# A change to a kernel

A Trainium2 kernel in raw Bass. Each change is traced through the code before it is run; then its result is given, and at the end why.

## The inputs

From the reference program:

~~~python
D_MODEL = 1024
BATCH = 1
SEQ = 512
DEPTH = 1
DEC_BATCH = 1
DEC_SEQ = 256
PAST_LEN = 128
MIX_W = D_MODEL
ATT_W = MIX_W // 2
ATT_HEADS = 4
ATT_V_DIM = ATT_W // ATT_HEADS
ATT_QK_DIM = ATT_V_DIM // 2
ROT_DIM = ATT_QK_DIM // 4
ROPE_THETA = 500000.0
Q_BLOCK = 128
M_W = MIX_W - ATT_W
M_HEADS = 4
M_HEAD_DIM = M_W // M_HEADS
M_CHUNK = 128
CONV_K = 5
N_GATES = 4 * M_HEADS
SPLITS = (ATT_W, ATT_W, ATT_W, M_W, M_W, M_W, M_W, N_GATES)
PROJ_W = sum(SPLITS)
SPLIT_AT = tuple(sum(SPLITS[:j + 1]) for j in range(len(SPLITS) - 1))
PEER_HEADS = 8
PEER_QDIM = 256
PEER_HALF = PEER_QDIM // 2
N_KEYS = 128
N_EXPERTS = N_KEYS * N_KEYS
PEER_TOPK = 16
PEER_BLOCK = 128
PLE_DIM = 256
EPS = 1e-6
kernel_name = "hymba_diffattn_mlstm_peer_encoder"
_drawn_inputs = setup_inputs
def setup_inputs(seed: int = 0) -> dict:
    key = jax.random.key(seed)
    ks = jax.random.split(key, 24)
    f32 = jnp.float32
    nrm = lambda k, shape, scale: jax.random.normal(k, shape, f32) * scale
    gain = lambda k, shape: 1.0 + 0.02 * jax.random.normal(k, shape, f32)
    f_bias = jnp.linspace(3.0, 6.0, M_HEADS, dtype=f32)
    zb = jnp.zeros((M_HEADS,), f32)
    gate_off = jnp.stack([zb, f_bias, zb, f_bias])
    gate_bias = (0.1 * jax.random.normal(ks[6], (DEPTH, 4, M_HEADS), f32) + gate_off).reshape(DEPTH, N_GATES)
    return {
        "x_prompt": nrm(ks[0], (BATCH, SEQ, D_MODEL), 1.0),
        "x_sample": nrm(ks[1], (DEC_BATCH, DEC_SEQ, D_MODEL), 1.0),
        "p_prompt": nrm(ks[2], (DEPTH, BATCH, SEQ, PLE_DIM), 1.0),
        "p_sample": nrm(ks[3], (DEPTH, DEC_BATCH, DEC_SEQ, PLE_DIM), 1.0),
        "norm_mix": gain(ks[4], (DEPTH, D_MODEL)),
        "w_in": nrm(ks[5], (DEPTH, D_MODEL, PROJ_W), D_MODEL ** -0.5),
        "gate_bias": gate_bias,
        "conv_qk": nrm(ks[7], (DEPTH, CONV_K, 2 * M_W), CONV_K ** -0.5),
        "lambda_qk": nrm(ks[8], (DEPTH, 4, ATT_QK_DIM), 0.1),
        "attn_gain": gain(ks[9], (DEPTH, ATT_V_DIM)),
        "mlstm_gain": gain(ks[10], (DEPTH, M_W)),
        "w_out": nrm(ks[11], (DEPTH, MIX_W, D_MODEL), MIX_W ** -0.5),
        "norm_ffn": gain(ks[12], (DEPTH, D_MODEL)),
        "peer_wq": nrm(ks[13], (DEPTH, D_MODEL, PEER_HEADS * PEER_QDIM), D_MODEL ** -0.5),
        "peer_subkeys": nrm(ks[14], (DEPTH, PEER_HEADS, 2, N_KEYS, PEER_HALF), PEER_HALF ** -0.5),
        "peer_u": nrm(ks[15], (DEPTH, N_EXPERTS, D_MODEL), D_MODEL ** -0.5),
        "peer_v": nrm(ks[16], (DEPTH, N_EXPERTS, D_MODEL), PEER_HEADS ** -0.5),
        "norm_ple": gain(ks[17], (DEPTH, D_MODEL)),
        "ple_w_gate": nrm(ks[18], (DEPTH, D_MODEL, D_MODEL), D_MODEL ** -0.5),
        "ple_w_proj": nrm(ks[19], (DEPTH, PLE_DIM, D_MODEL), PLE_DIM ** -0.5),
        "norm_final": gain(ks[20], (D_MODEL,)),
    }
def setup_inputs(seed=0):
    import zlib
    import numpy as np
    out = dict(_drawn_inputs(seed))
    spreads = {}
    factors = {'attn_gain': 9.719,
     'mlstm_gain': 8.529,
     'norm_ffn': 9.068,
     'norm_ple': 64.0,
     'norm_final': 8.674}
    for name, (base, spread) in spreads.items():
        noise = np.random.default_rng([zlib.crc32(name.encode()), seed]).standard_normal(out[name].shape)
        drawn = base * np.exp(spread * noise) if base else spread * noise
        out[name] = __import__('jax').numpy.asarray(drawn.astype(out[name].dtype))
    for name, factor in factors.items():
        out[name] = (out[name] * factor).astype(out[name].dtype)
    return out
~~~

## The kernel

This version passes the check below. Parts that the changes do not touch are left out, as marked.

~~~python
from contextlib import ExitStack
import concourse.bass as bass
from concourse import mybir
ALU = mybir.AluOpType
ACT = mybir.ActivationFunctionType
AX = mybir.AxisListType
F32 = mybir.dt.float32
U32 = mybir.dt.uint32
BF16 = mybir.dt.bfloat16
P = 128
D = 1024
DC = D // P
NT = 6
TOK = NT * P
SEQS = [(0, 4), (4, 2)]
H = 4
HALF = 8
QK = 64
NGATE = 16
PH = 8
K16 = 16
NSLOT = PH * K16
EPS = 1e-6
LAM_INIT = 0.2
# ... lines 25 to 41 stand in the diff
        def sb(name, shape, dt=F32):
# ... lines 43 to 49 stand in the diff
            for d in dims:
                n *= d
            assert at + n <= WORDS, (at, dims)
            v = arena[:, at:at + n]
            if len(dims) == 2:
                return v.rearrange("p (a b) -> p a b", a=dims[0])
            if len(dims) == 3:
                return v.rearrange("p (a b c) -> p a b c", a=dims[0], b=dims[1])
            return v
        X = view(0, NT, D)
        HT_AT = NT * D
        hT = view(HT_AT, DC, TOK)
        catT = hT
        W_AT = HT_AT + DC * TOK
        W = view(W_AT, 2, DC, 512)
        FREE = W_AT + 2 * DC * 512
# ... lines 66 to 68 left out
        at = FREE + 2 * H * (516 + 260)
# ... lines 70 to 98 left out
        uf = view(R1, 4, DC * NK)
        ubf = arena[:, R1 + 4 * D:R1 + 6 * D].bitcast(BF16)
        uh = [ubf[:, (2 * i) * D:(2 * i + 1) * D].rearrange("p (c n) -> p c n", c=DC) for i in range(2)]
        ul = [ubf[:, (2 * i + 1) * D:(2 * i + 2) * D].rearrange("p (c n) -> p c n", c=DC) for i in range(2)]
# ... lines 103 to 111 stand in the diff
        onehot = view(S_AT + 4096, NSLOT, K16)
        hn2 = view(S_AT, 2, D)
# ... lines 114 to 134 stand in the diff
        plp = view(O_AT + 1024, 2, 512)
        small = sb("small", [P, 1024])
        spos = [0]
        def tiny(*dims, dt=F32):
# ... lines 139 to 161 left out
        rstd = tiny(NT)
# ... lines 163 to 173 left out
        ars = tiny(NT * H)
        nmax = tiny(2, 2)
# ... lines 176 to 182 stand in the diff
            for d in dims:
# ... lines 184 to 190 stand in the diff
                v = v.rearrange("p (a b) -> p a b", a=dims[0])
# ... lines 192 to 203 stand in the diff
        bestv = peer_tiny(PH, K16)
        bestc = peer_tiny(PH, K16, dt=U32)
        rank_u = peer_tiny(NSLOT, dt=U32)
        rank = peer_tiny(NSLOT)
# ... lines 208 to 217 stand in the diff
        x_ready = [sem(f"x_ready{t}") for t in range(NT)]
        w_ready = [sem(f"w_ready{i}") for i in range(2)]
# ... lines 220 to 223 left out
        mk = sem("mk")
        N = {k: {e: sem(f"{k}_{e}") for e in ("ssq", "var", "rstd", "hn", "trans", "hT")}
# ... lines 226 to 248 left out
        x_split = sem("x_split")
        u_ready = [sem(f"u_ready{i}") for i in range(4)]
        uh_done, u_split = sem("uh_done"), sem("u_split")
        up_done = sem("up_done")
        gelu_done = sem("gelu_done")
        ga_out = [sem("ga_out0"), sem("ga_out1")]
        chosen, tab_trans, tab_done, gate_ready = sem("chosen"), sem("tab_trans"), sem("tab_done"), sem("gate_ready")
# ... lines 256 to 263 stand in the diff
        vl_done = sem("vl_done")
        act_done = sem("act_done")
        dn_done = sem("dn_done")
        add_done = sem("add_done")
# ... lines 268 to 273 left out
        def x_rows(t):
            src = x_a if t < 4 else x_b
            r = (t - seq_of(t)[0]) * P
            return src[r:r + P, :]
# ... lines 278 to 285 stand in the diff
            if not isinstance(value, int):
                eng.sem_inc(held[{nc.vector.engine: "dve", nc.gpsimd.engine: "pool", nc.scalar.engine: "act"}[eng.engine]], 1)
        w_blocks = [w_in[:, c:c + 512] for _, c in BLOCKS]
        w_blocks += [w_out[:, 512 * i:512 * i + 512] for i in range(2)]
# ... lines 290 to 301 left out
        def _(sp):
# ... lines 303 to 306 left out
            sp.dma_start(X[:, 0], x_rows(0)).then_inc(x_ready[0], 16)
            sp.dma_start(wbc, row_of(norm_mix)).then_inc(wbc_ready, 16)
            for t in range(1, NT):
                sp.dma_start(X[:, t], x_rows(t)).then_inc(x_ready[t], 16)
# ... lines 311 to 316 left out
            sp.dma_start(mgain, mlstm_gain).then_inc(consts_ready, 16)
# ... lines 318 to 323 left out
            for t in range(NT):
                sp.dma_start(X[:, t], x_rows(t)).then_inc(x_ready[t], 16)
            sp.wait_ge(att_done, NT * H)
            sp.wait_ge(cat_done, 2 * NT)
            sp.dma_start(wbc2, row_of(norm_ffn)).then_inc(wbc_ready, 16)
            sp.dma_start(subk, subkeysT).then_inc(subk_ready, 16)
# ... lines 330 to 332 left out
            sp.wait_ge(x_split, 2)
            with sp.Fori(0, NK // 4) as i:
# ... lines 335 to 352 stand in the diff
            sp.dma_start(pT[:, :, 512:TOK], pT_b.rearrange("(c p) n -> p c n", p=P)).then_inc(ple_ready, 16)
            sp.dma_start(wp, ple_w_proj.rearrange("(c p) n -> p c n", p=P)).then_inc(ple_ready, 16)
# ... lines 355 to 357 left out
            sp.dma_start(wbc2, row_of(norm_final)).then_inc(wbc_ready, 16)
# ... lines 359 to 366 left out
        def _(pool):
            g = nc.gpsimd
            g.memset(ident[:], 0.0).then_inc(mk, 1)
            g.iota(iota16, pattern=[[1, K16]], base=0, channel_multiplier=0,
                   allow_small_or_imprecise_dtypes=True).then_inc(mk, 1)
# ... lines 372 to 378 stand in the diff
            g.memset(preA[:, :, 514:516], 0.0).then_inc(made, 1)
            g.memset(preB[:, :, 0:2], 0.0).then_inc(made, 1)
# ... lines 381 to 388 stand in the diff
                                base=-row, pattern=[[0, P]], channel_multiplier=1).then_inc(made, 1)
            for h in range(H):
# ... lines 391 to 398 left out
                                        pattern=[[sign, P]], channel_multiplier=-sign).then_inc(w_mask, 1)
            for q in range(2 * PH):
# ... lines 401 to 422 stand in the diff
                for t in range(NT):
                    pe.wait_ge(N[k]["hn"], t + 1)
                    for half in range(2):
                        n = 2 * t + half
                        if n >= 2:
                            pe.wait_ge(N[k]["hT"], n - 1)
                        src = (hn if k == "mix" else hn2)[:, t % 2]
                        for c in range(4):
                            mm = nc.tensor.transpose(ps[:, half, c * P:(c + 1) * P],
                                                     src[:, (4 * half + c) * P:(4 * half + c + 1) * P], ident[:])
                        mm.then_inc(N[k]["trans"], 1)
            def contract(out, lhs, rhs, n=DC):
                for c in range(n):
                    mm = nc.tensor.matmul(out, lhs(c), rhs(c), start=(c == 0), stop=(c == n - 1))
# ... lines 437 to 439 left out
            pe.wait_ge(N["mix"]["hT"], 2 * NT)
            pe.wait_ge(consts_ready, 16 * 6)
            for kind in range(2):
                contract(ps[0:36, 2 + kind, :], lambda c: gw[:, c, kind, :], lambda c: hT[:, c, 0:512])
                contract(ps[0:36, 4 + kind, 0:256], lambda c: gw[:, c, kind, :],
                         lambda c: hT[:, c, 512:TOK]).then_inc(gates_done, 1)
# ... lines 446 to 452 left out
            def qk_transposes(u):
# ... lines 454 to 456 left out
                for c in range(4):
                    mm = nc.tensor.transpose(ps[:, 6 + u % 2, c * P:(c + 1) * P], stg[:, u % 2, c * P:(c + 1) * P], ident[:])
                mm.then_inc(qk_trans, 1)
            for n, (name, _) in enumerate(BLOCKS):
                pe.wait_ge(w_ready[n % 2], 16 * (n // 2 + 1))
                Wn = W[:, n % 2]
                if name in ("mq", "mk"):
                    for f in range(4):
                        for t0, nt in SEQS:
                            bank_free(grp)
                            mm = contract(ps[:, 2 + grp % 4, 0:nt * P], lambda c: Wn[:, c, f * P:(f + 1) * P],
# ... lines 468 to 470 left out
                else:
                    for t in range(NT):
                        bank_free(grp)
                        mm = contract(ps[:, 2 + grp % 4, :], lambda c: hT[:, c, t * P:(t + 1) * P], lambda c: Wn[:, c, :])
# ... lines 475 to 569 left out
            for i in range(2):
                n = NIN + i
                pe.wait_ge(w_ready[n % 2], 16 * (n // 2 + 1))
                for t in range(NT):
# ... lines 574 to 576 left out
                    mm = contract(ps[:, 2 + g % 4, :], lambda c: catT[:, c, t * P:(t + 1) * P], lambda c: W[:, n % 2, c, :])
# ... lines 578 to 581 left out
            for q in range(2 * PH):
# ... lines 583 to 587 left out
                for t0, nt in SEQS:
                    b = 2 + 2 * (q % 2) + (t0 > 0)
                    mm = contract(ps[:, b, 0:nt * P], lambda c: W[:, n % 2, c, (q % 4) * P:(q % 4 + 1) * P],
                                  lambda c: hT[:, c, t0 * P:(t0 + nt) * P])
                mm.then_inc(pq_done, 1)
                def score(q):
# ... lines 594 to 596 left out
                    for t in range(NT):
                        mm = nc.tensor.matmul(ps[:, 6 + t // 4, (t % 4) * P:(t % 4 + 1) * P], qT[:, q % 2, t * P:(t + 1) * P],
                                              subk[:, q, :], start=True, stop=True)
                    mm.then_inc(ps_done, 1)
# ... lines 601 to 603 left out
            pe.sem_inc(up_done, 2)
            pe.sem_inc(g_mm, 2)
            def up(n, k):
                pe.wait_ge(u_split, n + 5)
                pe.wait_ge(gelu_done, n + 1)
                for c in range(DC):
                    for w, x in ((uh, xh), (uh, xl), (ul, xh)):
                        for b in range(2):
                            mm = nc.tensor.matmul(ps[:, 2 * (k % 2) + b, 0:HALF_T], w[k % 2][:, c, :],
                                                  x[:, c, b * HALF_T:(b + 1) * HALF_T],
                                                  start=(c == 0 and w is uh and x is xh),
                                                  stop=(c == DC - 1 and w is ul))
                mm.then_inc(up_done, 1)
            def gate_matrices(n, k):
# ... lines 618 to 630 stand in the diff
            pe.wait_ge(x_split, 2)
# ... lines 632 to 661 stand in the diff
            pe.wait_ge(x_done, 1)
            norm_transposes("ple")
            pe.wait_ge(N["ple"]["hT"], 2 * NT)
# ... lines 665 to 676 left out
        def _(act):
            a = nc.scalar
            def norm(k):
                for t in range(NT):
# ... lines 681 to 685 left out
                    a.activation(j, X[:, t], ACT.Square, accum_out=ssq[:, t:t + 1]).then_inc(N[k]["ssq"], 1)
                act.wait_ge(N[k]["var"], 1)
                a.activation(rstd, var, ACT.Sqrt).then_inc(N[k]["rstd"], 1)
            def norm_copies(k):
                for n in range(2 * NT):
                    t, half = divmod(n, 2)
# ... lines 692 to 696 left out
            def qk_copy(u):
                act.wait_ge(qk_trans, u + 1)
                t, part = u % NT, u // NT
# ... lines 700 to 797 left out
            for t in range(NT):
# ... lines 799 to 802 left out
                for h in range(H):
                    ins = a.activation(catT[:, H + h, t * P:(t + 1) * P], ps[:, 1, h * P:(h + 1) * P], ACT.Copy,
                                       scale=mgain[:, h:h + 1])
                ins.then_inc(cat_done, 1)
# ... lines 807 to 809 left out
            for q in range(2 * PH):
# ... lines 811 to 813 left out
                a.activation(qT[:, q % 2, 0:512], ps[:, 2 + 2 * (q % 2), :], ACT.Copy)
                a.activation(qT[:, q % 2, 512:TOK], ps[:, 3 + 2 * (q % 2), 0:256], ACT.Copy).then_inc(pq_copied, 1)
            act.sem_inc(gelu_done, 2)
# ... lines 817 to 822 stand in the diff
                a.activation(gst_a[:, k % 2].rearrange("p (b n) -> p b n", b=2),
                             ps[:, 2 * (k % 2):2 * (k % 2) + 2, 0:HALF_T], ACT.Gelu).then_inc(gelu_done, 1)
                wait_for(act, gelu_done, n + 3)
                act.dma_start(scr_a[bass.ds(n, 1)].rearrange("o p n -> (o p) n"), gst_a[:, k % 2]).then_inc(ga_out[k % 2], 16)
            def gate_exps(t):
                wait_for(act, best_ready, t + 1)
                a.activation(gate, bestv.rearrange("p a b -> p (a b)"), ACT.Exp).then_inc(gate_e, 1)
            def load_scores(t):
                wait_for(act, chosen, t)
                act.dma_start(now, scr_s[bass.ds(t, 1)].rearrange("o p q n -> (o p) (q n)")).then_inc(now_ready, 16)
            for q in range(2):
# ... lines 834 to 867 stand in the diff
            for g in range(2 * NT):
# ... lines 869 to 875 left out
        def _(dve):
            v = nc.vector
            steps = [0]
            def link(ins):
                steps[0] += 1
                ins.then_inc(dve_step, 1)
                dve.wait_ge(dve_step, steps[0])
            def norm(k, gain, loads):
# ... lines 884 to 886 left out
                dve.wait_ge(N[k]["rstd"], 1)
                dve.wait_ge(wbc_ready, 16 * loads)
                for t in range(NT):
# ... lines 890 to 894 left out
                    v.scalar_tensor_tensor((hn if k == "mix" else hn2)[:, t % 2], X[:, t], rstd[:, t:t + 1], gain,
                                           ALU.mult, ALU.mult).then_inc(y_ready if k == "fin" else N[k]["hn"], 1)
# ... lines 897 to 960 left out
            KSCALE = float(P) ** -0.5
# ... lines 962 to 1024 left out
            for t in range(NT):
                for arr, r in ((att, ars), (mo, mrs)):
                    x = arr[:, t].rearrange("p (h n) -> p h n", h=H)
                    v.tensor_tensor(x, x, r[:, t * H:(t + 1) * H].unsqueeze(2).to_broadcast([P, H, P]),
                                    ALU.mult).then_inc(cnorm, 1)
            for g in range(2 * NT):
# ... lines 1031 to 1034 left out
                v.tensor_tensor(x, ps[:, 2 + g % 4, :], x, ALU.add).then_inc(out_added, 1)
            dve.wait_ge(out_added, 2 * NT)
            norm("ffn", wbc2, 2)
            for q in range(2 * PH):
                dve.wait_ge(ps_done, q + 1)
                if q >= 2:
                    dve.wait_ge(score_out[q % 2], 16 * (q // 2))
                v.tensor_copy(sst[:, q % 2, 0:4], ps[:, 6, :].rearrange("p (t n) -> p t n", t=4))
# ... lines 1043 to 1052 stand in the diff
                    k[0] += 1
                    ins.then_inc(topk_step, 1)
                    wait_for(dve, topk_step, t * TOPK_STEPS + k[0])
                def top16(vals, inds, src):
# ... lines 1057 to 1076 left out
                for shift, half, e in ((True, 0, e1), (False, 1, e2)):
# ... lines 1078 to 1084 left out
                    tlink(v.tensor_tensor(onehot, rank.unsqueeze(2).to_broadcast([P, NSLOT, K16]),
                                          iota16.unsqueeze(1).to_broadcast([P, NSLOT, K16]), ALU.is_equal))
                    yield
                    oh4 = onehot.rearrange("p (h j) r -> p h j r", h=PH)
                    tlink(v.tensor_tensor(oh4, oh4, topf[:, :, half].unsqueeze(2).to_broadcast([P, PH, K16, K16]), ALU.mult))
# ... lines 1090 to 1095 stand in the diff
                wait_for(dve, gate_e, t + 1)
                g3 = gate.rearrange("p (h n) -> p h n", h=PH)
                tlink(v.tensor_reduce(gsum, g3, AX.X, ALU.add))
                tlink(v.reciprocal(gsum, gsum))
# ... lines 1100 to 1192 stand in the diff
                dve.wait_ge(pg_sig, g + 1)
                if g >= 2:
                    dve.wait_ge(pp_used, g - 1)
                link(v.tensor_tensor(plp[:, g % 2], ps[:, 3 + 2 * (g % 2), :], sig[:, g % 2], ALU.mult))
                x = X[:, t, 512 * i:512 * i + 512]
                v.tensor_tensor(x, x, plp[:, g % 2], ALU.add).then_inc(pp_used, 1)
            dve.wait_ge(pp_used, 2 * NT)
            norm("fin", wbc2, 4)
def kernel(**inputs):
# ... lines 1202 to 1204 left out
    def arr(name):
        return np.ascontiguousarray(inputs[name])
# ... lines 1207 to 1211 left out
        for kind in range(2):
# ... lines 1213 to 1215 left out
    half = np.arange(0, 2 * HALF, 2, dtype=np.float32) / np.float32(2 * HALF)
# ... lines 1217 to 1219 left out
    arrays = {
# ... lines 1221 to 1224 left out
        "conv_w": arr("conv_qk")[0].T.reshape(2 * H, P, 5).transpose(1, 0, 2),
        "lambda_qk": arr("lambda_qk")[0], "attn_gain": arr("attn_gain")[0][:, None],
# ... lines 1227 to 1233 stand in the diff
    arrays = {k: np.ascontiguousarray(a) for k, a in arrays.items()}
    nc = bacc.Bacc("TRN2", target_bir_lowering=False, num_devices=1)
    args = [nc.dram_tensor(k, a.shape, mybir.dt.from_np(a.dtype), kind="ExternalInput").ap() for k, a in arrays.items()]
# ... lines 1237 to 1240 left out
~~~

## The check

Each version is built for the chip and then run in the instruction-level simulator with its race detector on. The run must end, and the outputs must be finite and agree with the reference within bounds. A version can fail by a data race, a semaphore race, a deadlock, NaN or inf, wrong values, a read of memory that it has not written, or a refusal by the build. The simulator fills memory that was never written with NaN and refuses most reads of bytes that still belong to an earlier tile.

## Change 1, to the kernel above

~~~diff
--- before.py
+++ after.py
@@ -25,17 +25,22 @@
 NEG = -3.0e38
 NK = 128
 TU = 8
-HALF_T = TOK // 2
+ND = NT - 1
+DTOK = ND * P
+HALF_T = DTOK // 2
+UNITS = P // TU
+RING = 2
+TAIL_ROWS = 6
+NBANK = 5
 GRP = 4
 NGRP = NK // GRP
-U_FIRST = 2
+U_FIRST = 4
 TOPK_STEPS = 48 + 2 + 25 + 10 + 1 + 2
-TABLE_STEPS = 5
 BLOCKS = [("mq", 1536), ("mk", 2048), ("mv", 2560), ("mo", 3072), ("aq", 0), ("ak", 512), ("av", 1024)]
 GATE0 = 3584
 NIN = len(BLOCKS)
 def hymba_layer(nc, x_a, x_b, pT_a, pT_b, norm_mix, w_in, gate_w, gate_b, conv_w, lambda_qk, attn_gain,
-                mlstm_gain, w_out, norm_ffn, peer_wq, subkeysT, uT, peer_v, norm_ple,
+                mlstm_gain, w_out, norm_ffn, peer_wq, subkeysT, uT, peer_u, peer_v, norm_ple,
                 ple_w_gate, ple_w_proj, norm_final, rope, y_a, y_b):
     ctx = ExitStack()
     with ctx:
@@ -43,7 +48,7 @@
             return ctx.enter_context(nc.sbuf_tensor(name, shape, dt))
         def sem(name):
             return ctx.enter_context(nc.semaphore(name))
-        WORDS = 48300
+        WORDS = 48640
         arena = sb("arena", [P, WORDS])
         def view(at, *dims):
             n = 1
@@ -103,9 +108,9 @@
         G_AT = R1 + 6 * D
         gst = view(G_AT, NK, P)
         X_AT = G_AT + NK * P
-        xbf = arena[:, X_AT:X_AT + DC * TOK].bitcast(BF16)
-        xh = xbf[:, 0:DC * TOK].rearrange("p (c n) -> p c n", c=DC)
-        xl = xbf[:, DC * TOK:2 * DC * TOK].rearrange("p (c n) -> p c n", c=DC)
+        xbf = arena[:, X_AT:X_AT + DC * DTOK].bitcast(BF16)
+        xh = xbf[:, 0:DC * DTOK].rearrange("p (c n) -> p c n", c=DC)
+        xl = xbf[:, DC * DTOK:2 * DC * DTOK].rearrange("p (c n) -> p c n", c=DC)
         S_AT = X_AT + DC * TOK
         now = view(S_AT, 2 * PH * P)
         cand = view(S_AT + 2048, PH, K16 * K16)
@@ -114,21 +119,25 @@
         junk2 = view(S_AT + 2 * D, D)
         wbc2 = view(S_AT + 3 * D, D)
         O_AT = S_AT + 6144
-        obf = arena[:, O_AT:O_AT + 4096].bitcast(BF16)
-        oh = [obf[:, i * 4096:(i + 1) * 4096].rearrange("p (t a n) -> p t a n", t=TU, a=4) for i in range(2)]
-        gst_a = view(O_AT + 4096, 2, TOK)
+        oh = view(O_AT, 2 * TU, 2, NK)
+        gst_a = view(O_AT + 4096, 2, DTOK)
+        E_AT = O_AT + 4096 + 2 * DTOK
+        xn = view(E_AT, D)
+        rows = [view(E_AT + D, D), view(X_AT + DC * DTOK, D)]
+        assert E_AT + 2 * D <= WORDS
         subk = view(O_AT, 2 * PH, P)
         qT = view(O_AT + 2048, 2, TOK)
         sst = view(O_AT + 3584, 2, NT, P)
-        assert O_AT + 4096 + 2 * TOK <= WORDS
+        assert X_AT + DC * DTOK + D <= S_AT
         vf = view(G_AT, 2, GRP, D)
         vbf = arena[:, G_AT + 2 * GRP * D:G_AT + 4 * GRP * D].bitcast(BF16).rearrange(
             "p (s a k n) -> p s a k n", s=2, a=2, k=GRP)
-        af = view(X_AT, 2, GRP, TOK)
-        gf = view(X_AT + 2 * GRP * TOK, 2, GRP, TOK)
-        abf = arena[:, O_AT:O_AT + 2 * GRP * TOK].bitcast(BF16).rearrange(
+        af = [view(at, GRP, DTOK) for at in (S_AT, X_AT)]
+        gf = [view(at + GRP * DTOK, GRP, DTOK) for at in (S_AT, X_AT)]
+        assert X_AT + 2 * GRP * DTOK <= X_AT + DC * DTOK
+        abf = arena[:, O_AT:O_AT + 2 * GRP * DTOK].bitcast(BF16).rearrange(
             "p (s a k n) -> p s a k n", s=2, a=2, k=GRP)
-        assert O_AT + 2 * GRP * TOK <= WORDS
+        assert O_AT + 2 * GRP * DTOK <= E_AT
         pT = view(X_AT, 2, TOK)
         wp = view(X_AT + 2 * TOK, 2, D)
         sig = view(O_AT, 2, 512)
@@ -176,7 +185,7 @@
         z = tiny(2, 2)
         rz = tiny(2)
         nl = tiny(1)
-        pk = sb("pk", [P, 2800])
+        pk = sb("pk", [P, 2740])
         kp = [0]
         def peer_tiny(*dims, dt=F32):
             n = 1
@@ -184,7 +193,7 @@
                 n *= d
             v = pk[:, kp[0]:kp[0] + n]
             kp[0] += n
-            assert kp[0] <= 2800
+            assert kp[0] <= 2740
             if dt != F32:
                 v = v.bitcast(dt)
             if len(dims) == 2:
@@ -192,12 +201,6 @@
             elif len(dims) == 3:
                 v = v.rearrange("p (a b c) -> p a b c", a=dims[0], b=dims[1])
             return v
-        def pk_bf16(*dims):
-            n = 1
-            for d in dims:
-                n *= d
-            v = peer_tiny(n // 2).bitcast(BF16)
-            return v.rearrange("p (a b) -> p a b", a=dims[0]) if len(dims) == 2 else v
         topv = peer_tiny(PH, 2, K16)
         topi = peer_tiny(PH, 2, K16, dt=U32)
         topf = peer_tiny(PH, 2, K16)
@@ -208,10 +211,14 @@
         e1 = peer_tiny(NSLOT)
         e2 = peer_tiny(NSLOT)
         gate = peer_tiny(NSLOT)
-        eT = pk_bf16(5, P)
-        rest = peer_tiny(2, P)
+        eT = peer_tiny(3, P)
         iota_f = peer_tiny(NK)
-        iota_b = pk_bf16(NK)
+        idx = peer_tiny(NSLOT, dt=U32)
+        idx_now = peer_tiny(RING, dt=U32)
+        gate0 = peer_tiny(NSLOT)
+        dots = peer_tiny(NSLOT)
+        coef = peer_tiny(NSLOT)
+        dots_now = peer_tiny(UNITS)
         gsum = peer_tiny(PH)
         iota16 = peer_tiny(K16)
         ps = ctx.enter_context(nc.psum_tensor("ps", [P, 8, 512], F32))
@@ -256,8 +263,13 @@
         oh_ready = sem("oh_ready")
         g_mm, g_evac = sem("g_mm"), sem("g_evac")
         g_out = sem("g_out")
-        x_done, weighed, table_step = sem("x_done"), sem("weighed"), sem("table_step")
+        x_done, weighed = sem("x_done"), sem("weighed")
         held = {e: sem(f"held_{e}") for e in ("dve", "pool", "act")}
+        idx_ready, idx_staged = sem("idx_ready"), sem("idx_staged")
+        row_ready = [sem("row_ready0"), sem("row_ready1")]
+        row_used = sem("row_used")
+        dots_copied, dots_done, coef_gelu, coef_done, xn_done = (sem(n) for n in (
+            "dots_copied", "dots_done", "coef_gelu", "coef_done", "xn_done"))
         v_ready = [sem("v_ready0"), sem("v_ready1")]
         ga_ready = [sem("ga_ready0"), sem("ga_ready1")]
         vh_done = sem("vh_done")
@@ -278,8 +290,8 @@
         def row_of(w):
             return w.rearrange("(a n) -> a n", a=1).to_broadcast([P, D])
         scr_s = nc.dram_tensor("scr_scores", (NT, P, 2 * PH, P), F32, kind="Internal").ap()
-        scr_a = nc.dram_tensor("scr_gelu", (NK, P, TOK), F32, kind="Internal").ap()
-        scr_g = nc.dram_tensor("scr_gates", (NK, P, TOK), F32, kind="Internal").ap()
+        scr_a = nc.dram_tensor("scr_gelu", (NK, P, DTOK), F32, kind="Internal").ap()
+        scr_g = nc.dram_tensor("scr_gates", (NK, P, DTOK), F32, kind="Internal").ap()
         v_rows = peer_v.rearrange("(a b) d -> a b d", b=NK)
         def wait_for(eng, signal, value):
             eng.wait_ge(signal, value)
@@ -335,18 +347,27 @@
                 for k in range(4):
                     sp.wait_ge(u_split, i * 4 + k + 1)
                     sp.dma_start(uf[:, k], uT[bass.ds(i * 4 + k, 1)].rearrange("o p n -> (o p) n")).then_inc(u_ready[k], 16)
-            sp.wait_ge(g_out, 16 * NT + 16)
+            def load_v(g, b):
+                sp.wait_ge(vl_done, g * GRP + GRP)
+                sp.dma_start(vf[:, b], v_rows[:, bass.ds(g * GRP, GRP), :]).then_inc(v_ready[b], 16)
+            def load_weights(g, b):
+                sp.wait_ge(act_done, g * GRP + GRP)
+                sp.dma_start(af[b], scr_a[bass.ds(g * GRP, GRP)].rearrange("k p n -> p k n")).then_inc(ga_ready[b], 16)
+                sp.dma_start(gf[b], scr_g[bass.ds(g * GRP, GRP)].rearrange("k p n -> p k n")).then_inc(ga_ready[b], 16)
+            sp.wait_ge(g_out, 16 * ND + 16)
+            load_v(0, 0)
+            load_v(1, 1)
+            for b in range(2):
+                sp.wait_ge(ga_out[b], 16 * GRP // 2 + 16)
+            load_weights(0, 0)
+            sp.wait_ge(up_done, NK + 2)
             for b in range(2):
                 sp.wait_ge(ga_out[b], 16 * NK // 2 + 16)
-            sp.wait_ge(up_done, NK + 2)
-            with sp.Fori(0, NGRP // 2) as i:
+            load_weights(1, 1)
+            with sp.Fori(1, NGRP // 2) as i:
                 for b in range(2):
-                    k2 = i * (2 * GRP) + b * GRP
-                    sp.wait_ge(vl_done, k2 + GRP)
-                    sp.dma_start(vf[:, b], v_rows[:, bass.ds(k2, GRP), :]).then_inc(v_ready[b], 16)
-                    sp.wait_ge(act_done, k2 + GRP)
-                    sp.dma_start(af[:, b], scr_a[bass.ds(k2, GRP)].rearrange("k p n -> p k n")).then_inc(ga_ready[b], 16)
-                    sp.dma_start(gf[:, b], scr_g[bass.ds(k2, GRP)].rearrange("k p n -> p k n")).then_inc(ga_ready[b], 16)
+                    load_v(i * 2 + b, b)
+                    load_weights(i * 2 + b, b)
             sp.wait_ge(x_done, 1)
             sp.dma_start(wbc2, row_of(norm_ple)).then_inc(wbc_ready, 16)
             sp.dma_start(pT[:, :, 0:512], pT_a.rearrange("(c p) n -> p c n", p=P)).then_inc(ple_ready, 16)
@@ -372,7 +393,6 @@
             g.iota(iota_f, pattern=[[1, NK]], base=0, channel_multiplier=0,
                    allow_small_or_imprecise_dtypes=True).then_inc(mk, 1)
             pool.wait_ge(mk, 3)
-            g.tensor_copy(iota_b, iota_f).then_inc(mk, 1)
             g.affine_select(out=ident[:], in_=ident[:], compare_op=ALU.not_equal, fill=1.0, base=0,
                             pattern=[[-1, P]], channel_multiplier=1).then_inc(made, 1)
             g.memset(preA[:, :, 0:2], 0.0).then_inc(made, 1)
@@ -381,8 +401,9 @@
             g.memset(preB[:, :, 258:260], 0.0).then_inc(made, 1)
             g.memset(vm[:, :, :, P:P + 1], 1.0).then_inc(made, 1)
             pool.wait_ge(N["mix"]["hn"], NT)
+            pool.sem_inc(row_used, RING)
             g.memset(sel, 0.0).then_inc(mk, 1)
-            pool.wait_ge(mk, 5)
+            pool.wait_ge(mk, 4)
             for i in range(2 * H):
                 row = 32 * (i // H) + i % H
                 g.affine_select(out=sel[:, i], in_=sel[:, i], compare_op=ALU.not_equal, fill=-1.0,
@@ -401,22 +422,42 @@
                 pool.wait_ge(ps_copied, q + 1)
                 pool.dma_start(scr_s[:, :, q].rearrange("t p n -> p t n"), sst[:, q % 2]).then_inc(score_out[q % 2], 16)
             pool.sem_inc(u_split, 4)
-            with pool.Fori(0, NK // 4) as i:
+            def split_u(i, k):
+                n = i * 4 + k
+                wait_for(pool, u_ready[k], i * 16 + 16)
+                wait_for(pool, up_done, n + 1)
+                src = uf[:, k].rearrange("p (c n) -> p c n", c=DC)
+                g.tensor_copy(uh[k % 2], src).then_inc(uh_done, 1)
+                wait_for(pool, uh_done, n + 1)
+                g.tensor_tensor(ul[k % 2], src, uh[k % 2], ALU.subtract).then_inc(u_split, 1)
+            def gather(table, r, slot, first):
+                wait_for(pool, row_used, r + 1)
+                g.tensor_copy(idx_now[:, slot:slot + 1], idx[:, bass.ds(r - first, 1)]).then_inc(idx_staged, 1)
+                wait_for(pool, idx_staged, r + 1)
+                g.indirect_dma_start(out=rows[slot], out_offset=None, in_=table,
+                                     in_offset=bass.IndirectOffsetOnAxis(ap=idx_now[:, slot:slot + 1], axis=0),
+                                     ).then_inc(row_ready[slot], 16)
+            with pool.Fori(0, U_FIRST) as i:
                 for k in range(4):
-                    n = i * 4 + k
-                    wait_for(pool, u_ready[k], i * 16 + 16)
-                    wait_for(pool, up_done, n + 1)
-                    src = uf[:, k].rearrange("p (c n) -> p c n", c=DC)
-                    g.tensor_copy(uh[k % 2], src).then_inc(uh_done, 1)
-                    wait_for(pool, uh_done, n + 1)
-                    g.tensor_tensor(ul[k % 2], src, uh[k % 2], ALU.subtract).then_inc(u_split, 1)
+                    split_u(i, k)
+            pool.wait_ge(idx_ready, 1)
+            with pool.Fori(0, ND * UNITS // 4) as i:
+                for k in range(4):
+                    split_u(i + U_FIRST, k)
+                    gather(peer_u, i * 4 + k, k % 2, 0)
+            with pool.Fori(0, NK // 4 - U_FIRST - ND * UNITS // 4) as i:
+                for k in range(4):
+                    split_u(i + (U_FIRST + ND * UNITS // 4), k)
+                    for j in ((0, 1), (2, 3), (4,), (5,))[k]:
+                        gather(peer_u, i * TAIL_ROWS + (ND * UNITS + j), j % 2, 0)
             pool.sem_inc(vl_done, 2 * GRP)
             with pool.Fori(0, NGRP // 2) as i:
                 for b in range(2):
                     for k in range(GRP):
-                        n = i * (2 * GRP) + b * GRP + k
+                        n = i * (2 * GRP) + (b * GRP + k)
                         wait_for(pool, vh_done, n + 1)
                         g.tensor_tensor(vbf[:, b, 1, k], vf[:, b, k], vbf[:, b, 0, k], ALU.subtract).then_inc(vl_done, 1)
+                        gather(peer_v, n + NSLOT, k % 2, NSLOT)
         @block.tensor
         def _(pe):
             def norm_transposes(k):
@@ -618,13 +659,12 @@
                 pe.wait_ge(oh_ready, n + 1)
                 pe.wait_ge(g_evac, n + 1)
                 for i in range(TU):
-                    for part in range(3):
-                        mm = nc.tensor.matmul(ps[:, 4 + 2 * (k % 2) + i // 4, (i % 4) * P:(i % 4 + 1) * P],
-                                              oh[k % 2][:, i, 0, :], oh[k % 2][:, i, 1 + part, :],
-                                              start=(part == 0), stop=(part == 2))
+                    s = TU * (k % 2) + i
+                    mm = nc.tensor.matmul(ps[:, 4 + 2 * (k % 2) + i // 4, (i % 4) * P:(i % 4 + 1) * P],
+                                          oh[:, s, 0], oh[:, s, 1], start=True, stop=True)
                 mm.then_inc(g_mm, 1)
             def turn_tables(t):
-                pe.wait_ge(gate_ready, t + 1)
+                pe.wait_ge(gate_ready, t + 2)
                 for i, e in enumerate((e1, e2, gate)):
                     mm = nc.tensor.transpose(ps[:, 4, i * P:(i + 1) * P], e, ident[:])
                 mm.then_inc(tab_trans, 1)
@@ -632,30 +672,30 @@
             with pe.Fori(0, U_FIRST) as i:
                 for k in range(4):
                     up(i * 4 + k, k)
-            with pe.Fori(0, NT) as t:
+            with pe.Fori(0, ND) as t:
                 pe.wait_ge(g_evac, t * 16 + 2)
                 turn_tables(t)
-                with pe.Fori(0, P // TU // 4) as i:
+                with pe.Fori(0, UNITS // 4) as i:
                     for k in range(4):
                         up(t * 16 + i * 4 + (k + 4 * U_FIRST), k)
                         gate_matrices(t * 16 + i * 4 + k, k)
-            with pe.Fori(U_FIRST + 4 * NT, NK // 4) as i:
+            with pe.Fori(U_FIRST + 4 * ND, NK // 4) as i:
                 for k in range(4):
                     up(i * 4 + k, k)
             pe.wait_ge(gelu_done, NK + 2)
-            pe.wait_ge(g_evac, NT * 16 + 2)
-            pe.sem_inc(dn_done, 4 * NT)
+            pe.wait_ge(g_evac, ND * UNITS + 2)
+            pe.sem_inc(dn_done, 4 * ND)
             with pe.Fori(0, NGRP // 2) as i:
                 for b in range(2):
                     pe.wait_ge(vl_done, i * (2 * GRP) + (b * GRP + 3 * GRP))
                     pe.wait_ge(act_done, i * (2 * GRP) + (b * GRP + 3 * GRP))
-                    for o in range(2 * NT):
+                    for o in range(2 * ND):
                         t, half = divmod(o, 2)
-                        n = i * (4 * NT) + (b * 2 * NT + o)
-                        pe.wait_ge(add_done, n + 9)
+                        n = i * (4 * ND) + (b * 2 * ND + o)
+                        pe.wait_ge(add_done, n + (2 * ND - NBANK + 1))
                         for k in range(GRP):
                             for pa, pv in ((0, 0), (0, 1), (1, 0)):
-                                mm = nc.tensor.matmul(ps[:, (b * 2 * NT + o) % 8, :], abf[:, b, pa, k, t * P:(t + 1) * P],
+                                mm = nc.tensor.matmul(ps[:, o % NBANK, :], abf[:, b, pa, k, t * P:(t + 1) * P],
                                                       vbf[:, b, pv, k, half * 512:half * 512 + 512],
                                                       start=(k == 0 and pa + pv == 0), stop=(k == GRP - 1 and pa == 1))
                         mm.then_inc(dn_done, 1)
@@ -817,6 +857,13 @@
             for b in range(2):
                 act.sem_inc(ga_out[b], 16)
             act.sem_inc(g_out, 16)
+            act.sem_inc(g_evac, 2)
+            def evacuate(n, k, i):
+                wait_for(act, g_mm, n + 3)
+                for b in range(2):
+                    ins = a.activation(gst[:, :, bass.ds(i * (4 * TU) + (TU * k + 4 * b), 4)].rearrange("p k t -> p t k"),
+                                       ps[:, 4 + 2 * (k % 2) + b, :].rearrange("p (t k) -> p t k", t=4), ACT.Copy)
+                ins.then_inc(g_evac, 1)
             def gelu(n, k, pairs):
                 wait_for(act, ga_out[k % 2], pairs * 16 + 16)
                 wait_for(act, up_done, n + 3)
@@ -834,34 +881,45 @@
                 act.wait_ge(score_out[q], 16 * PH)
             act.wait_ge(x_split, 2)
             act.dma_start(now, scr_s[0].rearrange("p q n -> p (q n)")).then_inc(now_ready, 16)
-            gate_exps(0)
-            with act.Fori(0, U_FIRST) as i:
-                for k in range(4):
-                    gelu(i * 4 + k, k, i * 2 + k // 2)
-            QT = P // TU // 4
+            for part in range(2):
+                with act.Fori(part * U_FIRST // 2, (part + 1) * U_FIRST // 2) as i:
+                    for k in range(4):
+                        gelu(i * 4 + k, k, i * 2 + k // 2)
+                gate_exps(part)
+                if part == 0:
+                    load_scores(1)
+            QT = UNITS // 4
             def tile_gelus(t, more):
                 if more:
-                    load_scores(t + 1)
+                    load_scores(t + 2)
+                wait_for(act, g_out, t * 16 + 16)
                 for lo, hi in ((0, QT - 1), (QT - 1, QT)):
                     with act.Fori(lo, hi) as i:
                         for k in range(4):
                             gelu(t * 16 + i * 4 + (k + 4 * U_FIRST), k, t * 8 + i * 2 + (k // 2 + 2 * U_FIRST))
+                            evacuate(t * 16 + i * 4 + k, k, i)
                     if more and lo == 0:
-                        gate_exps(t + 1)
+                        gate_exps(t + 2)
                 wait_for(act, g_evac, t * 16 + 18)
                 act.dma_start(scr_g[:, :, bass.ds(t * P, P)].rearrange("k p n -> p k n"), gst).then_inc(g_out, 16)
-            with act.Fori(0, NT - 1) as t:
+            with act.Fori(0, ND - 1) as t:
                 tile_gelus(t, True)
-            tile_gelus(NT - 1, False)
-            with act.Fori(U_FIRST + 4 * NT, NK // 4) as i:
+            tile_gelus(ND - 1, False)
+            def first_part_of_v(i, b):
+                wait_for(act, v_ready[b], i * 16 + 16)
+                for k in range(GRP):
+                    a.activation(vbf[:, b, 0, k], vf[:, b, k], ACT.Copy).then_inc(vh_done, 1)
+            first_part_of_v(0, 0)
+            with act.Fori(U_FIRST + 4 * ND, NK // 4) as i:
                 for k in range(4):
                     gelu(i * 4 + k, k, i * 2 + k // 2)
-            with act.Fori(0, NGRP // 2) as i:
+            act.wait_ge(dots_done, 1)
+            a.activation(coef, dots, ACT.Gelu).then_inc(coef_gelu, 1)
+            first_part_of_v(0, 1)
+            with act.Fori(1, NGRP // 2) as i:
                 for b in range(2):
-                    wait_for(act, v_ready[b], i * 16 + 16)
-                    wait_for(act, dn_done, i * (4 * NT) + (b + 1) * 2 * NT)
-                    for k in range(GRP):
-                        a.activation(vbf[:, b, 0, k], vf[:, b, k], ACT.Copy).then_inc(vh_done, 1)
+                    wait_for(act, dn_done, i * (4 * ND) + (b + 1) * 2 * ND)
+                    first_part_of_v(i, b)
             act.wait_ge(x_done, 1)
             norm("ple")
             norm_copies("ple")
@@ -1043,10 +1101,11 @@
                 v.tensor_copy(sst[:, q % 2, 4:6], ps[:, 7, 0:256].rearrange("p (t n) -> p t n", t=2)).then_inc(ps_copied, 1)
                 if q == 1:
                     dve.wait_ge(N["ffn"]["hT"], 2 * NT)
-                    v.tensor_copy(xh, hT).then_inc(x_split, 1)
+                    v.tensor_copy(xh, hT[:, :, P:TOK]).then_inc(x_split, 1)
                     dve.wait_ge(x_split, 1)
-                    v.tensor_tensor(xl, hT, xh, ALU.subtract).then_inc(x_split, 1)
-            dve.wait_ge(mk, 4)
+                    v.tensor_tensor(xl, hT[:, :, P:TOK], xh, ALU.subtract).then_inc(x_split, 1)
+                    v.scalar_tensor_tensor(xn, X[:, 0], rstd[:, 0:1], wbc2, ALU.mult, ALU.mult).then_inc(xn_done, 1)
+            dve.wait_ge(mk, 3)
             def choose(t):
                 k = [0]
                 def tlink(ins):
@@ -1090,6 +1149,9 @@
                     yield
                     tlink(v.tensor_reduce(e, onehot, AX.X, ALU.add))
                     yield
+                if isinstance(t, int) and t == 0:
+                    link(v.scalar_tensor_tensor(rank, e1, float(NK), e2, ALU.mult, ALU.add))
+                    v.tensor_copy(idx, rank).then_inc(idx_ready, 1)
                 tlink(v.tensor_copy(gsum, bestv[:, :, 0]))
                 v.tensor_tensor(bestv, bestv, gsum.unsqueeze(2).to_broadcast([P, PH, K16]), ALU.subtract).then_inc(best_ready, 1)
                 yield "exp"
@@ -1100,93 +1162,108 @@
                 (v.tensor_tensor(g3, g3, gsum.unsqueeze(2).to_broadcast([P, PH, K16]), ALU.mult)).then_inc(gate_ready, 1)
                 assert k[0] == TOPK_STEPS, k[0]
             def tables(t):
-                k = [0]
-                def tlink(ins):
-                    k[0] += 1
-                    ins.then_inc(table_step, 1)
-                    wait_for(dve, table_step, t * TABLE_STEPS + k[0])
                 wait_for(dve, tab_trans, t + 1)
-                v.tensor_copy(eT[:, 0:2].rearrange("p a n -> p (a n)"), ps[:, 4, 0:2 * P])
-                g = ps[:, 4, 2 * P:3 * P]
-                tlink(v.tensor_copy(eT[:, 2], g))
-                tlink(v.tensor_tensor(rest[:, 0], g, eT[:, 2], ALU.subtract))
-                tlink(v.tensor_copy(eT[:, 3], rest[:, 0]))
-                tlink(v.tensor_tensor(rest[:, 1], rest[:, 0], eT[:, 3], ALU.subtract))
-                tlink(v.tensor_copy(eT[:, 4], rest[:, 1]))
-                assert k[0] == TABLE_STEPS
+                v.tensor_copy(eT.rearrange("p a n -> p (a n)"), ps[:, 4, 0:3 * P]).then_inc(tab_done, 1)
+                wait_for(dve, tab_done, t + 1)
+            def dot(pairs, r, col):
+                wait_for(dve, row_ready[r % 2], pairs * 16 + 16)
+                x = rows[r % 2]
+                v.tensor_tensor_reduce(x, x, xn, 1.0, 0.0, ALU.mult, ALU.add, dots_now[:, col:col + 1]).then_inc(row_used, 1)
+            def keep_dots(at, n, used, turn):
+                wait_for(dve, row_used, used)
+                v.tensor_copy(dots[:, bass.ds(at, n)], dots_now[:, 0:n]).then_inc(dots_copied, 1)
+                wait_for(dve, dots_copied, turn + 1)
             def build(n, j):
                 wait_for(dve, g_mm, n + 1)
                 for i in range(TU):
-                    col = TU * j + i
-                    v.tensor_scalar(oh[j % 2][:, i, 0, :], iota_b, eT[:, 0, col:col + 1], None, ALU.is_equal)
-                    for part in range(3):
-                        ins = v.tensor_scalar(oh[j % 2][:, i, 1 + part, :], iota_b, eT[:, 1, col:col + 1],
-                                              eT[:, 2 + part, col:col + 1], ALU.is_equal, ALU.mult)
+                    col, s = TU * j + i, TU * (j % 2) + i
+                    v.tensor_scalar(oh[:, s, 0], iota_f, eT[:, 0, col:col + 1], None, ALU.is_equal)
+                    ins = v.tensor_scalar(oh[:, s, 1], iota_f, eT[:, 1, col:col + 1], eT[:, 2, col:col + 1],
+                                          ALU.is_equal, ALU.mult)
                 ins.then_inc(oh_ready, 1)
-            def evacuate(n, j):
-                wait_for(dve, g_mm, n + 3)
-                for b in range(2):
-                    col = TU * j + 4 * b
-                    ins = v.tensor_copy(gst[:, :, col:col + 4].rearrange("p k t -> p t k"),
-                                        ps[:, 4 + 2 * (j % 2) + b, :].rearrange("p (t k) -> p t k", t=4))
-                ins.then_inc(g_evac, 1)
             def tile_gates(t, following):
                 tables(t)
                 steps = following
-                for j in range(P // TU + 1):
-                    if j < P // TU:
-                        build(t * 16 + j, j)
-                    if j == 1:
-                        wait_for(dve, g_out, t * 16 + 16)
-                    if j >= 1:
-                        evacuate(t * 16 + j - 1, j - 1)
-                    if steps is not None and 1 <= j:
-                        for _ in range(4 if j < 12 else 100):
-                            if next(steps, "end") in ("exp", "end") and j < 13:
-                                break
-            v.sem_inc(g_evac, 2)
+                at_exp, left = False, 4
+                for j in range(P // TU):
+                    build(t * 16 + j, j)
+                    dot(t * 8 + j // 2, j, j)
+                    while steps is not None and j >= 1 and (at_exp is False or j == 13):
+                        stop = next(steps, "end")
+                        left -= 1
+                        at_exp = at_exp or stop == "exp"
+                        if stop == "end" or (j < 12 and left == 0) or (at_exp and j < 13):
+                            break
+                    left = 4
+                keep_dots(t * UNITS, UNITS, t * UNITS + (UNITS + 2), t)
+            dve.wait_ge(xn_done, 1)
             for _ in choose(0):
                 pass
-            with dve.Fori(0, NT - 1) as t:
-                tile_gates(t, choose(t + 1))
-            tile_gates(NT - 1, None)
+            dve.wait_ge(gate_ready, 1)
+            link(v.tensor_copy(gate0, gate))
+            for _ in choose(1):
+                pass
+            with dve.Fori(0, ND - 1) as t:
+                tile_gates(t, choose(t + 2))
+            tile_gates(ND - 1, None)
+            with dve.Fori(0, NK // 4 - U_FIRST - ND * UNITS // 4) as i:
+                for j in range(TAIL_ROWS):
+                    dot(i * (TAIL_ROWS // 2) + (ND * UNITS // 2 + j // 2), j, j)
+                keep_dots(i * TAIL_ROWS + ND * UNITS, TAIL_ROWS, i * TAIL_ROWS + (ND * UNITS + TAIL_ROWS + 2), i + ND)
+            v.memset(rz, 0.0).then_inc(dots_done, 1)
             v.sem_inc(act_done, 2 * GRP)
-            v.sem_inc(add_done, 16)
-            wait_for(dve, gelu_done, NK + 2)
+            v.sem_inc(add_done, 2 * ND)
             def weigh(n, b, k, i):
                 if k == 0:
                     wait_for(dve, ga_ready[b], i * 32 + 32)
-                    wait_for(dve, dn_done, i * (4 * NT) + (b + 1) * 2 * NT)
-                x = af[:, b, k]
-                v.tensor_tensor(x, x, gf[:, b, k], ALU.mult).then_inc(weighed, 1)
+                x = af[b][:, k]
+                v.tensor_tensor(x, x, gf[b][:, k], ALU.mult).then_inc(weighed, 1)
                 dve.wait_ge(weighed, n * 2 + 1)
                 v.tensor_copy(abf[:, b, 0, k], x).then_inc(weighed, 1)
                 dve.wait_ge(weighed, n * 2 + 2)
                 v.tensor_tensor(abf[:, b, 1, k], x, abf[:, b, 0, k], ALU.subtract).then_inc(act_done, 1)
-            def add_banks(n0, b, outs):
+            def add_banks(n0, outs):
                 for o in outs:
                     t, half = divmod(o, 2)
-                    dve.wait_ge(dn_done, n0 + (o + 1 + 4 * NT))
-                    dve.wait_ge(add_done, n0 + (o + 5))
-                    x = X[:, t, half * 512:half * 512 + 512]
-                    v.tensor_tensor(x, ps[:, (b * 2 * NT + o) % 8, :], x, ALU.add).then_inc(add_done, 1)
+                    dve.wait_ge(dn_done, n0 + (o + 1 + 4 * ND))
+                    dve.wait_ge(add_done, n0 + (o + 1))
+                    x = X[:, t + 1, half * 512:half * 512 + 512]
+                    v.tensor_tensor(x, ps[:, o % NBANK, :], x, ALU.add).then_inc(add_done, 1)
+            def add_row(pairs, n, k):
+                wait_for(dve, row_ready[k % 2], pairs * 16 + 16)
+                wait_for(dve, row_used, n + (NSLOT + 2))
+                v.scalar_tensor_tensor(X[:, 0], rows[k % 2], coef[:, bass.ds(n, 1)], X[:, 0],
+                                       ALU.mult, ALU.add).then_inc(row_used, 1)
+            OUTS = ((0, 1, 2), (3, 4, 5), (6, 7), (8, 9))
             def group(i, b, more):
                 for k in range(GRP):
                     if more:
                         if b == 0:
+                            if k == 0:
+                                wait_for(dve, dn_done, i * (4 * ND) + 4 * ND)
                             weigh(i * (2 * GRP) + (GRP + k), 1, k, i)
                         else:
+                            if k == 0:
+                                wait_for(dve, dn_done, i * (4 * ND) + 6 * ND)
                             weigh(i * (2 * GRP) + (2 * GRP + k), 0, k, i + 1)
-                    add_banks(i * (4 * NT) + b * 2 * NT, b, range(3 * k, 3 * k + 3))
+                    add_row(i * GRP + (b * GRP // 2 + k // 2 + NSLOT // 2), i * (2 * GRP) + (b * GRP + k), k)
+                    add_banks(i * (4 * ND) + b * 2 * ND, OUTS[k])
             for k in range(GRP):
                 weigh(k, 0, k, 0)
+            dve.wait_ge(coef_gelu, 1)
+            v.tensor_tensor(coef, coef, gate0, ALU.mult).then_inc(coef_done, 1)
+            dve.wait_ge(coef_done, 1)
+            dve.wait_ge(gelu_done, NK + 2)
+            for b in range(2):
+                dve.wait_ge(ga_out[b], 16 * NK // 2 + 16)
             with dve.Fori(0, NGRP // 2 - 1) as i:
                 group(i, 0, True)
                 group(i, 1, True)
             group(NGRP // 2 - 1, 0, True)
             group(NGRP // 2 - 1, 1, False)
-            dve.wait_ge(add_done, NGRP * 2 * NT + 16)
-            v.memset(junk2[:, 0:1], 0.0).then_inc(x_done, 1)
+            dve.wait_ge(add_done, NGRP * 2 * ND + 2 * ND)
+            dve.wait_ge(row_used, 2 * NSLOT + 2)
+            v.memset(rz, 0.0).then_inc(x_done, 1)
             norm("ple", wbc2, 3)
             for g in range(2 * NT):
                 i, t = divmod(g, NT)
@@ -1227,7 +1304,8 @@
         "mlstm_gain": arr("mlstm_gain")[0].reshape(H, P).T,
         "w_out": arr("w_out")[0], "norm_ffn": arr("norm_ffn")[0], "peer_wq": arr("peer_wq")[0],
         "subkeysT": arr("peer_subkeys")[0].reshape(2 * PH, P, P).transpose(2, 0, 1),
-        "uT": arr("peer_u")[0].reshape(NK, NK, DC, P).transpose(1, 3, 2, 0).reshape(NK, P, DC * NK), "peer_v": arr("peer_v")[0], "norm_ple": arr("norm_ple")[0],
+        "uT": arr("peer_u")[0].reshape(NK, NK, DC, P).transpose(1, 3, 2, 0).reshape(NK, P, DC * NK),
+        "peer_u": arr("peer_u")[0], "peer_v": arr("peer_v")[0], "norm_ple": arr("norm_ple")[0],
         "ple_w_gate": arr("ple_w_gate")[0], "ple_w_proj": arr("ple_w_proj")[0],
         "norm_final": arr("norm_final"), "rope": rope,
     }
~~~

### Trace

**Step 1. Hunks in order.**
- Constants: ND=5, DTOK=640, HALF_T=320, UNITS=16, RING=2, TAIL_ROWS=6, NBANK=5, U_FIRST=4. `peer_u` becomes an argument.
- Arena is 48640 words. `xh`/`xl` shrink to 640 columns. `oh` is fp32. `xn` and `rows` are new, `gst_a` and `abf` shrink, and `af` and `gf` are re-placed.
- `pk` is 2740 words, with new `idx`, `idx_now`, `gate0`, `dots`, `coef`, `dots_now`.
- New semaphores include `idx_ready`, `row_ready`, `row_used`, `dots_done`. Scratch tensors `scr_a` and `scr_g` are 640 wide.
- SP: `load_v` and `load_weights`, with the first two groups peeled.
- Pool: `split_u` and `gather`, and `mk` waits lowered by one.
- PE: one gate matmul per token, five token tiles, five PSUM banks for the down product.
- ACT: takes over `evacuate`, and `first_part_of_v(0, 0)` moves ahead of the tail gelus.
- DVE: `xn`, two `choose` calls up front, `dot`, `keep_dots`, `add_row`, new `group`.
- Host: `peer_u` is passed.

**Step 2. Space in `pk`.** topv, topi, topf take 768. bestv, bestc, rank_u, rank bring 1280. e1, e2, gate bring 1664, eT 2048, iota_f 2176, idx 2304, idx_now 2306, gate0 2434, dots 2562, coef 2690, dots_now 2706, gsum 2714, iota16 2730. The assert at 2740 holds. In bytes, arena 194560 + pk 10960 + small 4096 = 209616. The Trainium skill gives about 208 KiB usable, leaving about 3,200 for `ident` (512 if fp32) and any unseen buffer. The printed growth is 1120 bytes, and no overflow can be shown.

**Step 3. Overlays.** `rows[1]` is X_AT+5120..6144, directly after `xh`/`xl` (5120 words) and ending at S_AT. `af[0]`,`gf[0]` take S_AT..+5120; `af[1]`,`gf[1]` take X_AT..+5120, clear of `rows[1]`. `abf` takes O_AT..+5120, below E_AT=O_AT+5376, where `xn` lies. `sst` ends at O_AT+5120, so writing `xn` during the score loop leaves it intact. These ranges are disjoint where they must be. R1 is left out, so the WORDS assert cannot be summed.

**Step 4. Is `xn` overwritten or read stale?** `cand` (S_AT+2048..4096) covers `wbc2`, an input of `xn`. `dve.wait_ge(xn_done, 1)` stands before `choose(0)`, so the read ends first. Is `mk` >= 3 enough for `iota_f`? Increments are ident, iota16, iota_f = 3; the fourth is the `sel` memset behind `pool.wait_ge(mk, 3)`. Both counts agree.

**Step 5. First trips of the row ring.** `row_used` starts at 2. gather(0) waits 1, gather(1) waits 2, gather(2) waits 3, which is dot(0). dot(0) waits `row_ready[0]` 16, and dot(2) waits `pairs*16+16` = 32. The main loop gives 80 rows and the tail 8*6=48, so 128 in all. `keep_dots` waits 18 at t=0, equal to 2+16. The index is e1*128+e2, matching the (a, b) layout of `peer_u`. The ring counts are consistent.

**Step 6. Main loop, t=0.** ACT gelus 0..15 surround `gate_exps(0)` and `gate_exps(1)`. PE `turn_tables(0)` waits `gate_ready` 2, which comes from choose(0) and choose(1). Then up(16) needs `u_split` 21 = 4+17, given by split 16. Gate matrix 0 needs `oh_ready` and `g_evac` >= 1, the latter starting at 2. ACT evacuate(0) needs `g_mm` 3 = 2+1. DVE holds at the exp until j=13, while ACT reaches `gate_exps(2)` after unit 11. Build 11 precedes that hold, so this exchange moves. A middle trip, t=2, shifts all counts by 32. The last, t=4, ends with up and gelu n=95, as 16+80=96 units are then done.

**Step 7. The moved V copy on ACT.** After `tile_gelus(ND - 1, False)` ACT runs `first_part_of_v(0, 0)`, whose first line is `wait_for(act, v_ready[b], i * 16 + 16)`, a wait for `v_ready[0]` >= 16. Only afterwards comes `with act.Fori(U_FIRST + 4 * ND, NK // 4)`, Fori(24, 32), gelus 96..127. Who gives `v_ready[0]`? SP `load_v(0, 0)` does, after `sp.wait_ge(vl_done, g * GRP + GRP)`, a wait for `vl_done` >= 4. `g_out` >= 96 before it is met by the five gate stores and the initial 16.

**Step 8. Who gives the first `vl_done`?** The printed increments are `pool.sem_inc(vl_done, 2 * GRP)` and the subtract in the V loop. The first stands after all three U loops of Pool; the second comes later still. Thus Pool must pass split_u(127) before SP can load V. That split waits `wait_for(pool, up_done, n + 1)`, 128. With `up_done` starting at 2, ups 0..125 must be complete.

**Step 9. How far do PE and Pool get while ACT waits?** `gelu_done` is 2+96=98. up(n) waits `gelu_done` >= n+1: up(96) needs 97, up(97) needs 98, and up(98) needs 99. The last requires gelu 96, which sits behind the ACT wait. `up_done` therefore stops at 2+98=100. Pool split 99 needs 100 and passes; split 100 needs 101 and stops, far before the `sem_inc`.

**Step 10. Could something open the circle?** Could an unseen initial increment help? The counts leave no room: the V loop's PE wait `b * GRP + 3 * GRP` is 12 for the first group, which is 8 plus four subtracts, and `v_ready` at 16 is exactly one DMA. Could Pool's `sem_inc` overtake? It follows in the same instruction stream over twenty further splits with blocking waits. Can DVE release anything? Its dots feed only `row_used`, not `up_done` or `gelu_done`. The circle is ACT (`v_ready[0]`) → SP (`vl_done`) → Pool (`up_done`) → PE (`gelu_done`) → ACT, with no slack.

**Step 11. Remaining places.** `load_weights(0, 0)` waits `ga_out` 48 each, two stores apiece, covering units 0..3. The DVE add loop starts `add_done` at 10 and PE waits n+6, consistent with five banks per ten outputs. `OUTS` lists all ten. `gate0` is copied behind `gate_ready` >= 1 and before choose(1). None of these is met before the stop, except the `gate0` copy, which is ordered.

**Step 12. Weighing.** No earlier race or refusal follows from the printed lines; the argument form of `tensor_tensor_reduce` stays an open build risk. The four-engine circle holds on every schedule, after gelu 95. The forecast is a hang, with ACT stopped on `v_ready[0]` and Pool on `up_done` >= 101.

Verdict before the run: it deadlocks (chance of passing: 3 in 100).

### Result

The version deadlocked.

~~~text
DeadlockException: Deadlock detected!
simulate(): machine quiescent with 44 timeline(s) still parked — deadlock:
  core 0 I-3331: parked on SemWait { wait: SyncWait { sync_type: semaphore, id: 199, ant_name: Some("gelu_done"), wait_mode: sem_ge_reg, wait_value: None, wait_reg: Some("PE_tmp_3328") }, receive_overhead_ns: 29 }
  core 0 I-3348: park
~~~

## Trying a fix

Steps 7 to 10 found it. I-3331 is PE's `gelu_done` wait (id 199), likely up(98) needing 99; the second line is cut at "park". Gelu 96 must not wait on V. Moving Pool's `sem_inc` alone fails: SP's U loads still need `u_split` 128 first.

~~~diff
--- before.py
+++ after.py
@@ -910,8 +910,8 @@
                 for k in range(GRP):
                     a.activation(vbf[:, b, 0, k], vf[:, b, k], ACT.Copy).then_inc(vh_done, 1)
-            first_part_of_v(0, 0)
             with act.Fori(U_FIRST + 4 * ND, NK // 4) as i:
                 for k in range(4):
                     gelu(i * 4 + k, k, i * 2 + k // 2)
+            first_part_of_v(0, 0)
             act.wait_ge(dots_done, 1)
             a.activation(coef, dots, ACT.Gelu).then_inc(coef_gelu, 1)
~~~

Gelus 96 to 127 now depend only on PE and their own stores, so `up_done` reaches 130, Pool passes split 127 and gives `vl_done` 8, and SP can load V. No count or address changes. The recounted down loop fits: `vl_done` 12 needs `add_row` 0, which precedes the bank adds. Those parts have not yet run, so a hidden race in the V rows, the weights or `coef` is the remaining risk, smaller than the evidence for the cure. Chance of passing: 82 in 100.

The patched version passed the check.

The run confirms the patched order as a whole, in the simulator and not on a chip. The patch cures the circle by placing the first V copy behind all the tail gelus. By the counts the copy could stand after gelu 123, so four gelus of order are not needed. The forecast's "now depend only on PE and their own stores" holds for direct waits; through PE, gelus 96 to 127 also need Pool, SP and DVE's dots.

## Why change 1 failed

The deciding rule comes from the code's own counts: an engine must not block on an event that needs its own later increments. In the earlier passing kernel every gelu stood before ACT's first V copy, which kept these lines safe. A chip would hang too (not run), as the Trainium skill's page on debugging hangs names unsatisfiable semaphore waits as a usual cause.

The trace in hindsight. The verdict was right, and steps 7 to 10 decided it. One link was incomplete: "ACT (`v_ready[0]`) → SP (`vl_done`)". At the stop SP is still in its U loads, since `u_split` ends at 4+100=104 and load 104 needs 105. The `vl_done` wait is a second obstacle behind it, and the circle closes either way.

Two slips stand in step 6. The first is "ACT gelus 0..15 surround `gate_exps(0)` and `gate_exps(1)`". Only `gate_exps(0)` lies between gelus 7 and 8; `gate_exps(1)` follows gelu 15, and the exchange still moves. The second is "A middle trip, t=2, shifts all counts by 32": the unit counts shift by 32, but the `gate_ready` wait `t + 2` shifts by 2 and the pair index `t * 8 + j // 2` by 16, which changes nothing in the verdict.

The run settles the build doubts of steps 2 and 12, the space total and the form of `tensor_tensor_reduce`, since the patched version keeps both and passed. The printed message shows the PE wait on `gelu_done` only; the values for ACT and Pool rest on the code. No second fault showed.

To carry over. When a wait for a later phase's load is moved ahead of the last steps of an engine's current phase, follow that load's release back through every engine and compute how many of the remaining steps it needs. Here the V copy had to come after gelu 123 at the earliest.
